# A change to a kernel

A Trainium2 kernel in raw Bass. Each change is traced through the code before it is run; then its result is given, and at the end why.

## The inputs

From the reference program:

~~~python
D_MODEL = 1024
BATCH = 1
SEQ = 256
DEPTH = 2
MEM_LEN = 256
HEAD_DIM = 64
ROPE_THETA = 10000.0
NORM_EPS = 1e-6
BLOCK = 128
SWA_HEADS = 8
SWA_KV_HEADS = 2
SWA_WINDOW = 128
MLA_HEADS = 8
MLA_Q_RANK = 384
MLA_KV_RANK = 256
MLA_NOPE_DIM = 64
MLA_ROPE_DIM = 32
MLA_V_DIM = 64
A_Q = SWA_HEADS * HEAD_DIM
A_KV = SWA_KV_HEADS * HEAD_DIM
EVEN_IN = A_Q + 2 * A_KV + MLA_Q_RANK + MLA_KV_RANK + MLA_ROPE_DIM
EVEN_SPLITS = [A_Q, A_Q + A_KV, A_Q + 2 * A_KV, A_Q + 2 * A_KV + MLA_Q_RANK,
               A_Q + 2 * A_KV + MLA_Q_RANK + MLA_KV_RANK]
EVEN_OUT = SWA_HEADS * HEAD_DIM + MLA_HEADS * MLA_V_DIM
DIL_HEADS = D_MODEL // HEAD_DIM
DIL_PATTERNS = ((128, 1), (512, 4), (2048, 16))
X_HEADS = 4
X_HEAD_DIM = 128
FFN_HIDDEN = -(-8 * D_MODEL // (3 * 256)) * 256
GRID_W = 64
CTX_LEN = 256
EPS = 1e-6
POOL_WINDOWS = (2, 4, 8, 16)
POOL_GROUPS = 4
POOL_GROUP_DIM = D_MODEL // 16
POOL_WIDTH = POOL_GROUPS * POOL_GROUP_DIM
SGU_CHUNK = 128
SGU_HEADS = 4
NA_KH = 8
def setup_inputs(seed=0):
    out = dict(first_inputs(seed))
    for name, value in second_inputs(seed + 1).items():
        if name != "x":
            out[name + "_2"] = value
    return out
def setup_inputs(seed=0):
    import zlib
    import numpy as np
    out = dict(_drawn_inputs(seed))
    spreads = {}
    factors = {'l0_mix_norm': 8.0,
     'l0_sinks': 7.463,
     'l0_q_norm': 8.0,
     'l0_kv_norm': 8.0,
     'l0_x_norm': 8.0,
     'l0_mem_norm': 8.0,
     'l0_ffn_norm': 6.231,
     'l1_mix_norm': 8.0,
     'l1_x_norm': 8.0,
     'l1_mem_norm': 8.0,
     'l1_ffn_norm': 6.571,
     'ctx_2': 21.48,
     'pool_scale_2': 2.708,
     'na_rpb_2': 7.528,
     'c_ctx_2': 8.0}
    for name, (base, spread) in spreads.items():
        noise = np.random.default_rng([zlib.crc32(name.encode()), seed]).standard_normal(out[name].shape)
        drawn = base * np.exp(spread * noise) if base else spread * noise
        out[name] = jnp.asarray(drawn.astype(out[name].dtype))
    for name, factor in factors.items():
        out[name] = (out[name] * factor).astype(out[name].dtype)
    return out
~~~

## The kernel

This version passes the check below. Parts that the changes do not touch are left out, as marked.

~~~python
from contextlib import ExitStack
import numpy as np
import concourse.bass as bass
from concourse import mybir
F32 = mybir.dt.float32
F32R = mybir.dt.float32r
I32 = mybir.dt.int32
ACT = mybir.ActivationFunctionType
ALU = mybir.AluOpType
AX = mybir.AxisListType
P = 128
D = 1024
KD = D // P
S = 256
# ... lines 15 to 21 left out
SLOT = 2048
# ... lines 23 to 41 left out
        at = base
# ... lines 43 to 47 left out
def constants():
# ... lines 49 to 88 left out
    spread = np.zeros((P, 4, P))
# ... lines 90 to 113 left out
def build(nc, A, out):
    vcol = vec_columns()
    ctx = ExitStack()
    with ctx:
# ... lines 118 to 121 left out
        XC = sb("resid", [P, KD, 2 * S])
# ... lines 123 to 127 left out
        WK = sb("work", [P, 6400])
# ... lines 129 to 132 left out
        SM = sb("scores", [P, 4, BANK])
        RSTD = sb("rstd", [P, 2 * S])
        PT = sb("probs_t", [P, 2, 2, BANK])
        VEC = sb("vec", [P, 256])
        MODC = sb("mod", [P, 96, 2])
        MGAIN = sb("mgain", [P, 2, KD, 2])
        SILC = sb("silc", [P, KD, 32])
        SINK = sb("sink", [P, 2, SWA_H])
        STAT = sb("stat", [P, 6, 8])
        EPSC = sb("eps", [P, 1])
# ... lines 143 to 145 left out
        PST = ctx.enter_context(nc.psum_tensor("pst", [P, BANK], F32))
        PSO = ctx.enter_context(nc.psum_tensor("pso", [P, BANK], F32))
        SCRATCH = VEC[:, 117:128]
# ... lines 149 to 151 left out
        SKEW = nc.dram_tensor("skew", [2, 120, 64, 127], F32, kind="Internal").ap()
# ... lines 153 to 156 left out
        def view(t, base, shape, p0=0, p1=P):
# ... lines 158 to 160 left out
            dims, step = [], 1
# ... lines 162 to 167 left out
        def wk(base, *shape, **kw):
            return view(WK, base, shape, **kw)
        class Pair:
            def __init__(self, high, low):
                self.high, self.low = high, low
            def tokens(self, lo, hi):
                return Pair(self.high[:, :, lo:hi], self.low[:, :, lo:hi])
# ... lines 175 to 201 left out
        mv = wk(2048, NB, 512)
        mq = wk(4352, MLA_H, S)
        mk = view(BIAS, 2048, (MLA_H, S))
        v_dil = wk(4096, NB, D)
        v_x = wk(3072, NB, 512)
        v_na = wk(4096, 2 * NB, 512)
        sq1 = wk(4352, KD, S)
        sq_x = view(BIAS, 0, (KD, S))
# ... lines 210 to 215 stand in the diff
        pool_a = wk(3072, NB, 4, S)
        po = wk(5120, 2, 2 * S)
        y_t = lambda T: wk(0, KD, T)
        out_nat, out_gain = wk(0, NB, D), wk(2048, D)
        OUT_T = ((PSS[0], PSO), (PSS[1], PST))
        lines = wk(0, 2, 127, p1=120)
# ... lines 222 to 230 left out
        hidden = lambda c, T: hr(2048 * (c % 2), 2048 // T, T)
# ... lines 232 to 234 left out
        def part(src, base, n, at=0):
# ... lines 236 to 242 left out
        mod_units = [(l, c) for l in range(2) for c in range(0, 6 * D, 256)]
        mod_used, ahead = [], []
        def modulation(n):
            for l, c in mod_units[len(mod_used):len(mod_used) + n]:
                unit(part(kp(A["w_mod_2"][l])[:, :, c:c + 256], 0, 256), split=False)
                mod_used.append(1)
# ... lines 249 to 251 left out
        def ffn2_turns(T):
            n = FFN2 // P * T // 2048
            turns = [("in", 0)]
            for c in range(n):
                turns += ([("in", c + 1)] if c + 1 < n else []) + [("out", c)]
            return turns
# ... lines 258 to 345 left out
        pieces, raw_at, landed, after, arrivals = {}, {}, {}, {}, []
# ... lines 347 to 430 left out
        acc_full = sem("acc_full")
        acc_free = [sem(f"acc_free{i}") for i in range(4)]
# ... lines 433 to 436 left out
        sq_done = sem("sq_done")
# ... lines 438 to 461 left out
        b2_in = sem("b2_in")
# ... lines 463 to 469 left out
        split_free = {}
# ... lines 471 to 503 left out
        def norm_chunks(T):
            return lead_chunks(at_pair.tokens(0, S)) if T == S else chunks(at_pair.tokens(0, T), KD, T)
        def mem_chunks():
            return chunks(at_pair.tokens(S, 2 * S), KD, S)
# ... lines 508 to 514 left out
        def _(pe):
# ... lines 516 to 521 left out
            def take(kt, n, base=0):
                s = st["split"]
                assert order[st["unit"]][0]
                st["unit"] += 1
                st["split"] += 1
                pe.wait_ge(w_low, split_pieces[s])
                return view(WH, SLOT * (s % NSPLIT), (SLOT,)), view(WL, SLOT * (s % NSPLIT), (SLOT,))
            def grid(w, kt, n, base=0):
                return [x[:, base:base + kt * n].rearrange("p (k n) -> p k n", k=kt) for x in w]
            def used():
                split_free[st["split"] - 1] = (acc_full, st["acc"])
            def bank():
                g = st["acc"]
                st["acc"] += 1
                if g >= 4:
                    pe.wait_ge(acc_free[g % 4], g // 4)
                return PSACC[g % 4]
            def need(n):
                if n > waited[0]:
                    pe.wait_ge(stored, n)
                    waited[0] = n
            def product(dst, triples):
                n = len(triples)
                for i, ((lh, ll), (rh, rl)) in enumerate(triples):
                    mm(dst, lh, rh, start=i == 0, stop=False)
                    mm(dst, lh, rl, start=False, stop=False)
                    ins = mm(dst, ll, rh, start=False, stop=i == n - 1)
                return ins
# ... lines 550 to 569 left out
            def turned(w, cols, src, kt, T, M=P, ready=None):
                wh, wl = w
                def group(m):
                    return lambda b: [
                        (b[0:M, T * j:T * j + T],
                         [((wh[:, k, cols[i]:cols[i] + M], wl[:, k, cols[i]:cols[i] + M]),
                           (src.high[:, k, 0:T], src.low[:, k, 0:T])) for k in range(kt)])
                        for j, i in enumerate(m)]
                groups_of([group(m) for m in banks(len(cols), T)], ready)
# ... lines 579 to 587 left out
            def project(n, src, T=S, ready=None, m=2, kt=KD):
                for i in range(n):
                    turned(grid(take(kt, m * P), kt, m * P), [P * j for j in range(m)], src, kt, T,
                           ready=ready if i == 0 else None)
                    used()
            def values(n, src=None, blocks=(0, 1), ready=None):
                for i in range(n):
                    straight(grid(take(KD, 256), KD, 256), 256, src or at_pair, KD, list(blocks),
                             ready if i == 0 else None)
                    used()
# ... lines 598 to 628 left out
            def all_columns():
                while st["pair"] < st["freed"] // 2:
                    columns()
            def mean_square(sq, nt, T):
                b, w = bank(), T // 4
                for k in range(nt):
                    st["sq"] += 1
                    pe.wait_ge(sq_done, st["sq"])
                    for j in range(4):
                        ins = mm(b[32 * j:32 * j + 32, 0:w], ones[:, 0:32], sq[:, k, w * j:w * j + w],
                                 start=k == 0, stop=k == nt - 1)
                ins.then_inc(acc_full, 1)
            def spread(T, at=0, dst=PST, to=None, column=False):
                w, sel = T // 4, const("spread")
                to = at if to is None else to
                st["spread"] += 1
                pe.wait_ge(root_done, st["spread"])
                for j in range(4):
                    ins = mm(dst[:, to + w * j:to + w * j + w], sel[:, P * j:P * j + P], RSTD[:, at:at + w],
                             start=True, stop=True)
                if column:
                    for j in range(4):
                        lo = w * (j % 2)
                        ins = mm(dst[lo:lo + w, T + j // 2:T + j // 2 + 1], RSTD[:, at:at + w], sel[:, P * j:P * j + 1],
                                 start=True, stop=True)
                ins.then_inc(spread_done, 1)
# ... lines 655 to 743 left out
            def heads_product(stores):
# ... lines 745 to 755 left out
                def rest():
                    part(3, KD).then_inc(acc_full, 1)
# ... lines 758 to 760 left out
            def by_tile(T):
                base = st["store"]
                if T == S:
                    st["store"] += 5
                    return lambda k: base + (k + 1 if k < 2 else k // 2 + 2)
                st["store"] += KD
                return lambda k: base + k + 1
            def turn_out(u, g):
# ... lines 769 to 773 left out
                for k in (2 * u, 2 * u + 1):
                    if u == 3:
                        pe.wait_ge(res_done, 1)
                        if k == KD - 1:
                            copied(g)
                    for t in range(NB):
# ... lines 780 to 785 stand in the diff
                return lambda k: base + k + 1
            def turn_in(src):
                for j in range(4):
                    b = bank()
                    for i in range(2):
                        for t in range(NB):
                            ins = nc.tensor.transpose(b[:, (2 * i + t) * P:(2 * i + t + 1) * P],
                                                      src[:, t, P * (2 * j + i):P * (2 * j + i + 1)], ident)
                    ins.then_inc(acc_full, 1)
# ... lines 795 to 800 left out
            nc.tensor.transpose(b[:, 128:244], raw_vec[0:116, 1, :], ident[0:116, 0:116]).then_inc(acc_full, 1)
# ... lines 802 to 805 left out
            for l in range(2):
                ready = one_by_one() if l else by_tile(S)
# ... lines 808 to 882 left out
                ready = one_by_one()
# ... lines 884 to 898 left out
                        st["store"] += tiles // 2
# ... lines 900 to 910 left out
            for l in range(2):
                T = 2 * S if l == 0 else S
                blocks = list(range(T // P))
                if l == 0:
                    need(st["store"])
                    wa, a = grid(take(KD, 256), KD, 256), st["split"] - 1
                    straight(wa, 256, at_pair, KD, [2, 3])
                    mean_square(sq1, KD, S)
                    wb, bb = grid(take(KD, 256), KD, 256), st["split"] - 1
                    b = bank()
                    for j, t in enumerate((2, 3)):
                        ins = product(b[:, 256 * j:256 * j + 256],
                                      [((at_pair.high[:, k, P * t:P * t + P], at_pair.low[:, k, P * t:P * t + P]),
                                        (wb[0][:, k, :], wb[1][:, k, :])) for k in range(KD)])
                        if j == 0:
                            spread(S)
                    ins.then_inc(acc_full, 1)
                    straight(wa, 256, at_pair, KD, [0, 1], by_tile(S))
                    split_free[a] = (acc_full, st["acc"])
                    straight(wb, 256, at_pair, KD, [0, 1])
# ... lines 931 to 941 stand in the diff
                    ins = nc.tensor.transpose(b[:, P * h:P * h + P], raw_sgu[:, h, :], ident)
                ins.then_inc(acc_full, 1)
                project(1, at_pair, T)
                if l == 0:
                    spread(S, at=P, dst=PSO, to=0)
                copied(st["acc"] - len(banks(2, T)) - 1)
                pe.wait_ge(b2_in, 16 * 6 * (l + 1))
                for s in range(T // S):
# ... lines 950 to 955 left out
                    ins.then_inc(acc_full, 1)
                for s in range(T // S):
                    g0 = st["acc"] - T // S
                    pe.wait_ge(acc_free[g0 % 4], g0 // 4 + 1)
# ... lines 960 to 962 left out
                    ins.then_inc(acc_full, 1)
                pe.wait_ge(ln_done, 4 if l == 0 else 6)
                for s in range(T // S):
                    b = bank()
                    for h in range(4):
                        lo = 64 * (h % 2)
                        for c in range(NB):
                            at = S * (h // 2) + P * c
                            mm(b[lo:lo + 64, at:at + P], vs[:, NB * s + c, 64 * h:64 * h + 64], sgu_t[:, h, :],
                               start=True, stop=False)
# ... lines 973 to 980 stand in the diff
                        values(1, blocks=[0, 1, 2, 3])
                    if i:
# ... lines 983 to 985 left out
                def gate_tail(stores):
                    gates.append(take(8, P))
                    turned(grid(gates[0], 8, P), [0], at_pair, KD, T)
# ... lines 989 to 1011 left out
                ready = by_tile(T)
# ... lines 1013 to 1015 left out
                def step():
                    if l == 0:
                        modulate((PSO, PSS[0]), PSS[1])
                for kind, c in ffn2_turns(T):
                    if kind == "in":
                        for m in range(tiles // 2):
                            project(1, at_pair, T, ready=ready)
                            ready = None
                            step()
                        st["store"] += tiles * T // BANK
                        done[c] = st["store"]
                    else:
# ... lines 1028 to 1033 stand in the diff
                                step()
                            if last and m:
                                turn_out(m - 1, st["acc"] - 2)
                        if last:
                            turn_out(3, st["acc"] - 1)
                if l == 0:
                    all_columns()
# ... lines 1041 to 1043 left out
        def _(pool):
            st = {"phase": 0, "rot": 0, "task": 0, "acc": 0}
            go = lambda: fence(pool, st)
            nc.gpsimd.memset(EPSC[:], EPS).then_inc(pad_zero, 1)
            nc.gpsimd.memset(SILC[:], 0.0).then_inc(pad_zero, 1)
            def skew():
# ... lines 1050 to 1056 left out
                for i in range(16):
                    pool.wait_ge(w_low, split_pieces[ffn_split[0] + 2 * i - 1])
                    l, j = i // 8, i % 8
                    src = bass.AP(tensor=WK[:].tensor, offset=127 * l, ap=[[6400, 120], [0, 8], [1, 127]])
                    pool.dma_start(SKEW[l][:, 8 * j:8 * j + 8, :], src).then_inc(skew_w, 16)
            def rope(raw, cosv, name):
                for g, r in zip(rotated[name], raw):
                    pool.wait_ge(acc_full, g + 1)
                    nc.gpsimd.tensor_tensor(r, r, cosv(r), ALU.mult).then_inc(rot_done, 1)
# ... lines 1066 to 1076 left out
            def bias(l):
                if l == 0:
                    pool.wait_ge(skew_w, 16 * 18)
                for r in range(4):
                    for i in range(4):
                        src = bass.AP(tensor=SKEW.tensor, offset=(l * 120 + i + 7 - r) * 64 * 127 + 63,
# ... lines 1083 to 1106 left out
        def _(act):
# ... lines 1108 to 1117 left out
            def bank():
                g = st["acc"]
                st["acc"] += 1
                act.wait_ge(acc_full, g + 1)
                return PSACC[g % 4], acc_free[g % 4]
            def split(n=1):
                for _ in range(n):
                    s = st["split"]
                    if s >= len(split_ids):
                        return
                    st["split"] += 1
                    u = split_ids[s]
                    if s >= NSPLIT:
                        act.wait_ge(*split_free[s - NSPLIT])
                    for n, (w0, nw, _) in enumerate(pieces[u]):
                        act.wait_ge(w_full[landed[u, n][0]], landed[u, n][1])
                        r = raw_at[u, n]
                        nc.scalar.activation(WH[:, s % NSPLIT, w0:w0 + nw], RAW[:, r:r + nw], ACT.Copy)\
                            .then_inc(w_high, 1)
            def copy_out(dst, src=lambda b: b[:, 0:BANK], scale=1.0):
                b, free = bank()
                nc.scalar.activation(dst, src(b), ACT.Copy, scale=scale).then_inc(free, 1)
# ... lines 1140 to 1142 left out
            def squares(src, sq, nt, T, res=False):
                nc.scalar.activation(SCRATCH[:, st["roots"] % 11:st["roots"] % 11 + 1], EPSC[:], ACT.Sqrt)
                st["roots"] += 1
                for k in range(nt):
                    if res:
                        g = st["res"][k * len(st["res"]) // nt]
                        act.wait_ge(acc_free[g % 4], g // 4 + 1)
                    nc.scalar.activation(sq[:, k, 0:T], src[:, k, 0:T], ACT.Square).then_inc(sq_done, 1)
            def residual_squares(units, sq, T, gain=None):
                nc.scalar.activation(SCRATCH[:, st["roots"] % 11:st["roots"] % 11 + 1], EPSC[:], ACT.Sqrt)
                st["roots"] += 1
                n = KD * T // BANK
                for u in range(units):
                    if u < units - 1:
                        split()
                    for i in range(n * u // units, n * (u + 1) // units):
                        g = st["acc"] + i
                        act.wait_ge(acc_free[g % 4], g // 4 + 1)
                        for k in range(KD * i // n, KD * (i + 1) // n):
# ... lines 1162 to 1167 stand in the diff
                for u in range(units):
                    if u < units - 1:
                        split()
                    for i in range(4 * u // units, 4 * (u + 1) // units):
                        g = st["acc"] + i
                        act.wait_ge(acc_free[g % 4], g // 4 + 1)
# ... lines 1174 to 1177 left out
                        for k in (2 * i, 2 * i + 1):
                            nc.scalar.activation(sq1[:, k, :], XC[:, k, 0:S], ACT.Square).then_inc(sq_done, 1)
                st["acc"] += 4
            def root(nt, T, at=0, bias=EPSC):
                b, free = bank()
                w = T // 4
                nc.scalar.activation(RSTD[:, at:at + w], b[:, 0:w], ACT.Sqrt, scale=1.0 / (nt * P),
                                     bias=bias[:]).then_inc(free, 1)
            def tmp_like(i, d):
                return view(PT, BANK * (2 + i % 2), tuple(d.shape[1:]))
            def highs(dsts, ready=None):
                for d in dsts:
# ... lines 1190 to 1194 left out
                    else:
                        act.wait_ge(*ready)
                    nc.scalar.activation(d.high, tmp_like(i, d.high), ACT.Copy).then_inc(high_done, 1)
            def shifted_highs(l, which, T, dsts=None, s0=0, k=0):
                for d in norm_chunks(T) if dsts is None else dsts:
                    i = st["store"]
                    st["store"] += 1
                    st["val"] += 1
                    act.wait_ge(val_done, st["val"])
                    t = tmp_like(i, d.high)
                    for j in range(d.high.shape[1]):
                        for s in range(T // S):
                            c, m = slice(S * s, S * s + S), 48 * l + 24 * which + k
                            ins = nc.scalar.activation(d.high[:, j, c], t[:, j, c], ACT.Identity,
                                                       bias=MODC[:, m, s0 + s:s0 + s + 1])
                        k += 1
                    ins.then_inc(high_done, 1)
# ... lines 1212 to 1264 left out
            def modulation_rows(upto):
                while st["pair"] < upto:
                    p = st["pair"]
                    st["pair"] += 1
                    act.wait_ge(w_free, 2 * p + 2)
                    nc.scalar.activation(RSTD[:], pair_bank[p][:], ACT.Copy).then_inc(rows_copied, 1)
# ... lines 1271 to 1276 left out
            b, free = bank()
# ... lines 1278 to 1284 left out
            for l in range(2):
                if l == 0:
# ... lines 1287 to 1302 left out
                    b, free = bank()
# ... lines 1304 to 1339 left out
                else:
# ... lines 1341 to 1351 left out
                    def v_lead(i):
                        b, free = bank()
# ... lines 1354 to 1387 left out
                for kind, c in ffn_turns:
                    tiles = FFN_CHUNKS[c][1]
                    if kind == "in":
                        for m in range(0, tiles, 2):
# ... lines 1392 to 1397 left out
                            act.wait_ge(acc_free[g % 4], g // 4 + 1)
# ... lines 1399 to 1421 left out
                    elif l and (kind, c) == ffn_turns[2]:
                        st["acc"] += 4
                        split(2)
                        for k in range(KD):
                            nc.scalar.activation(sq_ctx[:, k, :], XC[:, k, S:2 * S], ACT.Square).then_inc(sq_done, 1)
# ... lines 1427 to 1431 left out
            for l in range(2):
                T = 2 * S if l == 0 else S
                if l == 0:
                    copy_out(pn[:, 2:4, :], shape2)
                    root(KD, S, bias=EPS2)
                    shifted_highs(0, 0, S)
# ... lines 1438 to 1447 stand in the diff
                    lo = 64 * (g % 2)
                    act.dma_start(wpool[lo:lo + 64, g // 2, lo:lo + 64], A["w_pool_2"][l, g]).then_inc(b2_in, 16)
# ... lines 1450 to 1455 stand in the diff
                if l == 0:
                    root(KD, S, at=P)
# ... lines 1458 to 1460 left out
                nc.scalar.activation(BN[:, 0:nb, 8], BN[:, 0:nb, 7], ACT.Sqrt, bias=EPSC[:]).then_inc(ln_root, 1)
# ... lines 1462 to 1466 left out
                for s in range(T // S):
                    g = st["acc"]
                    st["acc"] += 1
                    highs([pot(T).tokens(S * s, S * s + S)], ready=(acc_free[g % 4], g // 4 + 1))
                for s in range(T // S):
                    g = st["acc"]
                    st["acc"] += 1
                    highs([sot(T).tokens(S * s, S * s + S)], ready=(acc_free[g % 4], g // 4 + 1))
                for i in range(2):
# ... lines 1476 to 1481 stand in the diff
                        copy_out(k_t(4, 2 * S)[:, 2 * i + m, :])
                    split()
# ... lines 1484 to 1491 left out
                for b3 in range(3):
                    for m in range(KD):
                        b, free = bank()
                        i = st["sig"]
                        if b3 or m >= 2:
                            g = st["acc"] - 1 - 3
                            act.wait_ge(acc_free[g % 4], g // 4 + 1)
                        nc.scalar.activation(SM[:, i % 2, 0:T], b[:, 0:T], ACT.Sigmoid).then_inc(free, 1)
# ... lines 1500 to 1511 left out
                for kind, c in ffn2_turns(T):
                    if kind == "in":
                        for m in range(0, tiles, 2):
# ... lines 1515 to 1517 left out
                            for n in banks(2, T):
                                b, free = bank()
# ... lines 1520 to 1524 left out
                                highs([hidden(c, T).tiles(m + n[0], m + n[-1] + 1)],
                                      ready=(acc_free[g % 4], g // 4 + 1))
                            split()
                    else:
# ... lines 1529 to 1531 left out
                        if l and (kind, c) == ffn2_turns(T)[-1]:
# ... lines 1533 to 1535 left out
                            for u in range(4):
                                act.wait_ge(turned_out, u + 1)
                                for t in range(NB):
                                    if t:
                                        act.wait_ge(fin_y, 2 * u + 1)
                                    nc.scalar.activation(SM[:, 2 + t, 0:S], OUT_T[t][u // 2][:, S * (u % 2):S * (u % 2) + S],
                                                         ACT.Square, accum_out=STAT[:, t, u:u + 1]).then_inc(fin_sq, 1)
                            act.wait_ge(fin_root, 1)
                            nc.scalar.activation(RCOL, RCOL, ACT.Sqrt, scale=1.0 / D, bias=EPSC[:]).then_inc(fin_root, 1)
                            act.wait_ge(fin_root, 3)
                            for j in range(2):
                                y = out_nat[:, 1, BANK * j:BANK * j + BANK]
                                nc.scalar.activation(y, y, ACT.Copy, scale=RCOL[:, 1:2]).then_inc(fin_out, 1)
# ... lines 1549 to 1555 stand in the diff
                if l == 0:
                    modulation_rows(len(mod_units) // 2)
            act.wait_ge(out_sem, 32)
            assert st["split"] == len(split_ids)
        @block.vector
        def _(dve):
            st = {"phase": 0, "chain": 0, "acc": 0, "task": 0, "rot": 0, "sig": 0, "split": 0, "store": 0, "mod": 0,
                  "relu": 0, "turned": 0, "spread": 0}
# ... lines 1564 to 1566 left out
            BIG = 3.0e38
# ... lines 1568 to 1571 left out
            def bank():
                g = st["acc"]
                st["acc"] += 1
                dve.wait_ge(acc_full, g + 1)
                return PSACC[g % 4], acc_free[g % 4]
            def own(free):
                dve.wait_ge(free, (st["acc"] - 1) // 4 + 1)
            def split(n=1):
                for _ in range(n):
                    s = st["split"]
                    if s >= len(split_ids):
                        return
                    st["split"] += 1
                    u = split_ids[s]
                    done = split_pieces[s] - len(pieces[u])
                    for n, (w0, nw, _) in enumerate(pieces[u]):
                        dve.wait_ge(w_high, done + n + 1)
                        r, c = raw_at[u, n], slice(w0, w0 + nw)
                        V.tensor_tensor(WL[:, s % NSPLIT, c], RAW[:, r:r + nw], WH[:, s % NSPLIT, c].bitcast(F32),
                                        ALU.subtract).then_inc(w_low, 1)
                        raw_free[u, n] = (w_low, done + n + 1)
            def tmp_like(i, d):
                return view(PT, BANK * (2 + i % 2), tuple(d.shape[1:]))
            def low():
                i, d, shifts = pending.pop(0)
                dve.wait_ge(high_done, i + 1)
                t, high = tmp_like(i, d.low), d.high.bitcast(F32)
# ... lines 1599 to 1616 left out
            def inverted(T, at=0):
                g = st["acc"]
                st["acc"] += 1
                dve.wait_ge(acc_free[g % 4], g // 4 + 1)
                w = T // 4
                V.reciprocal(RSTD[:, at:at + w], RSTD[:, at:at + w]).then_inc(root_done, 1)
            def spreaded():
                st["spread"] += 1
                dve.wait_ge(spread_done, st["spread"])
# ... lines 1626 to 1661 left out
            def mod_tiles(l, which, dsts, T, s0=0, k=0):
                for d in dsts:
                    i = room()
                    t = tmp_like(i, d.high)
                    parts = [(k + j, j, s) for j in range(d.high.shape[1]) for s in range(T // S)]
                    for kk, j, s in parts:
                        c, x = slice(S * s, S * s + S), slice(S * (s + s0), S * (s + s0) + S)
                        ins = V.scalar_tensor_tensor(t[:, j, c], XC[:, kk, x], MGAIN[:, which, kk, s + s0:s + s0 + 1],
                                                     PST[:, x], ALU.mult, ALU.mult)
                    ins.then_inc(val_done, 1)
                    pending.append((i, d, [(j, slice(S * s, S * s + S),
                                            MODC[:, 48 * l + 24 * which + kk, s + s0:s + s0 + 1]) for kk, j, s in parts]))
                    k += d.high.shape[1]
                flush()
            def mod_norm(l, which, T):
                rstd(T)
                mod_tiles(l, which, norm_chunks(T), T)
# ... lines 1679 to 1711 left out
            def modulation(upto):
                while st["mod"] < upto:
                    p = st["mod"]
                    st["mod"] += 1
                    dve.wait_ge(cols_full, p + 1)
                    bm = vcol["b_mod_2"] + 4 * p
                    bias = VEC[:, bm:bm + 4]
                    new = MODC[:, 4 * p:4 * p + 4, :]
                    parts = cols_bank[p][:].rearrange("p (c g r) -> p c r g", c=4, r=32)[:, :, 0:2, :]
                    V.tensor_reduce(new, parts, AX.X, ALU.add).then_inc(cols_free, 1)
                    dve.wait_ge(cols_free, p + 1)
                    V.tensor_tensor(new, new, bass.AP(tensor=bias.tensor, offset=bias.offset,
                                                      ap=[list(bias.ap[0]), list(bias.ap[1]), [0, 2]]), ALU.add)
            def rope(raw, sinv, wide=None):
                def turned(ins):
                    st["turned"] += 1
                    ins.then_inc(rope_done, 1)
                    dve.wait_ge(rope_done, st["turned"])
                dve.wait_ge(stored, st["store"])
                for i, r in enumerate(raw):
                    b, free = bank()
# ... lines 1733 to 1736 left out
                    V.tensor_tensor(tmp, rot, sinv(r), ALU.mult).then_inc(free, 1)
# ... lines 1738 to 1746 left out
            def final_tiles(u):
# ... lines 1748 to 1750 left out
                for t in (1, 0):
                    if t == 0:
                        dve.wait_ge(fin_sq, 2 * u + 1)
# ... lines 1754 to 1759 stand in the diff
                    dst = XC[:, m[0]:m[-1] + 1, 0:S]
                    V.tensor_tensor(dst, dst, b[:, 0:BANK].rearrange("p (a n) -> p a n", a=2), ALU.add)\
                        .then_inc(free, 1)
                else:
                    for j, k in enumerate(m):
                        for s in range(T // S):
                            c = slice(S * s, S * s + S)
# ... lines 1767 to 1770 left out
                    ins.then_inc(free, 1)
                own(free)
            def attention(tasks, mods=0, lead=None):
# ... lines 1774 to 1781 left out
                def maxima(j):
# ... lines 1783 to 1793 left out
                    else:
                        for n in (a, a + 1):
                            h = tasks[n]["sink"]
                            low = BIG if h is None else SINK[:, 1, h:h + 1]
                            fold(n, 0, low, 0)
                            fold(n, 1, low, 1).then_inc(max_done, 1)
# ... lines 1800 to 1868 left out
            for l in range(2):
# ... lines 1870 to 1935 left out
                for kind, c in ffn_turns:
                    tiles = FFN_CHUNKS[c][1]
                    if kind == "in":
                        for m in range(0, tiles, 2):
                            g = st["acc"]
                            st["acc"] += 1
                            gate = SM[:, st["sig"] % 2, :].rearrange("p (a n) -> p a n", a=2)
# ... lines 1943 to 1951 left out
                            b, free = bank()
                            i = room()
                            d = hidden(c, S).tiles(m, m + 2)
                            V.tensor_tensor(TMP[:, i % 2, :].rearrange("p (a n) -> p a n", a=2), gate,
                                            b[:].rearrange("p (a n) -> p a n", a=2), ALU.mult).then_inc(free, 1)
# ... lines 1957 to 1983 left out
            for l in range(2):
                T = 2 * S if l == 0 else S
                if l == 0:
                    st["acc"] += 1
                    rstd(S)
                    mod_tiles(0, 0, norm_chunks(S), S)
                    split(2)
# ... lines 1991 to 2000 stand in the diff
                    link(V.bn_stats(BN[:, b, 0:6], vs[:, b, :]))
                    V.bn_aggr(BN[:, b, 6:8], BN[:, b, 0:6]).then_inc(bn_done, 1)
                dve.wait_ge(ln_root, l + 1)
                link(V.reciprocal(BN[:, 0:nb, 8], BN[:, 0:nb, 8]))
                for b in range(nb):
                    V.tensor_scalar(vs[:, b, :], vs[:, b, :], BN[:, b, 6:7], BN[:, b, 8:9], ALU.subtract,
                                    ALU.mult).then_inc(ln_done, 1)
# ... lines 2008 to 2017 left out
                for s in range(T // S):
                    b, free = bank()
# ... lines 2020 to 2022 left out
                    V.tensor_scalar(t[:, 1, :], b[:, S:2 * S], VEC[:, ps + 1:ps + 2], None, ALU.mult).then_inc(free, 1)
                    pending.append((i, pot(T).tokens(S * s, S * s + S), None))
                for s in range(T // S):
                    b, free = bank()
                    i = room()
                    c = slice(S * s, S * s + S)
                    V.tensor_tensor(TMP[:, i % 2, :].rearrange("p (a n) -> p a n", a=2),
                                    b[:, 0:BANK].rearrange("p (a n) -> p a n", a=2),
# ... lines 2031 to 2042 stand in the diff
                mod_gain(l, 1)
                for b3 in range(3):
                    for m in range(KD):
                        g = st["acc"]
                        st["acc"] += 1
                        dve.wait_ge(acc_free[g % 4], g // 4 + 1)
                        b, free = bank()
# ... lines 2050 to 2057 left out
                        V.tensor_tensor(tmp if b3 else y, SM[:, i % 2, 0:T], b[:, 0:T], ALU.mult).then_inc(free, 1)
# ... lines 2059 to 2079 left out
                for kind, c in ffn2_turns(T):
# ... lines 2081 to 2083 left out
                    if kind == "in":
                        for m in range(0, tiles, 2):
# ... lines 2086 to 2088 left out
                            for n in banks(2, T):
                                b, free = bank()
# ... lines 2091 to 2093 left out
                                V.tensor_tensor(TMP[:, i % 2, :], SM[:, st["sig"] % 2, :], b[:], ALU.mult)\
                                    .then_inc(free, 1)
                                st["sig"] += 1
                                pending.append((i, hidden(c, T).tiles(m + n[0], m + n[-1] + 1), None))
                                flush()
                            split()
                    else:
                        if l == 0 and (kind, c) == ffn2_turns(T)[-1]:
                            mod_gain(1, 0)
# ... lines 2103 to 2108 stand in the diff
                            if i < nu - 1 or (kind, c) != ffn2_turns(T)[-1]:
                                split()
                            if last and i:
# ... lines 2112 to 2117 left out
            V.tensor_reduce(RCOL, STAT[:, 0:2, 0:4], AX.X, ALU.add).then_inc(fin_root, 1)
# ... lines 2119 to 2121 left out
            for j in range(2):
# ... lines 2123 to 2125 left out
                V.tensor_scalar(y, y, RCOL[:, 0:1], None, ALU.mult).then_inc(fin_half, 1)
# ... lines 2127 to 2179 left out
~~~

## The check

Each version is built for the chip and then run in the instruction-level simulator with its race detector on. The run must end, and the outputs must be finite and agree with the reference within bounds. A version can fail by a data race, a semaphore race, a deadlock, NaN or inf, wrong values, a read of memory that it has not written, or a refusal by the build. The simulator fills memory that was never written with NaN and refuses most reads of bytes that still belong to an earlier tile.

## Change 1, to the kernel above

~~~diff
--- before.py
+++ after.py
@@ -210,6 +210,7 @@
         sq2 = wk(0, KD, 2 * S)
         sq_ctx = wk(0, KD, S)
         sq_last = view(SM, 0, (KD, S))
+        sq_half = (wk(0, KD, S), sq_last)
         pn = wk(0, 4, S)
         u_t = lambda T: wk(1024, 2, T)
         vs = wk(2048, 4, S)
@@ -780,6 +781,29 @@
                         ins = nc.tensor.transpose(OUT_T[t][k // 4][:, P * (k % 4):P * (k % 4) + P],
                                                   XC[:, k, P * t:P * t + P], ident)
                 ins.then_inc(turned_out, 1)
+            def last_product(src, step):
+                x, far = src.tokens(0, S), src.tokens(S, 2 * S)
+                four = [P * j for j in range(4)]
+                wa, a = grid(take(4, 512), 4, 512), st["split"] - 1
+                turned(wa, four, x, 4, S)
+                step()
+                wb, b = grid(take(4, 512), 4, 512), st["split"] - 1
+                turned(wb, four, x, 4, S)
+                all_columns()
+                turned(wa, four[0:2], far, 4, S)
+                mean_square(sq_half[0], KD, S)
+                acc = bank()
+                for j in range(2):
+                    c = slice(P * (2 + j), P * (3 + j))
+                    ins = product(acc[:, S * j:S * j + S],
+                                  [((wa[0][:, k, c], wa[1][:, k, c]), (far.high[:, k, :], far.low[:, k, :]))
+                                   for k in range(4)])
+                    if j == 0:
+                        spread(S)
+                ins.then_inc(acc_full, 1)
+                split_free[a] = (acc_full, st["acc"])
+                turned(wb, four, far, 4, S)
+                split_free[b] = (acc_full, st["acc"])
             def one_by_one():
                 base = st["store"]
                 st["store"] += KD
@@ -931,11 +955,10 @@
                     split_free[bb] = (acc_full, st["acc"])
                     mean_square(sq_last, KD, S)
                 else:
-                    mean_square(sq2, KD, 2 * S)
-                    spread(2 * S)
-                    ready = by_tile(2 * S)
-                    values(1, blocks=blocks, ready=ready)
+                    values(1, blocks=blocks, ready=by_tile(S))
+                    mean_square(sq_half[1], KD, S)
                     values(1, blocks=blocks)
+                    spread(S, at=S)
                 b = bank()
                 pe.wait_ge(sgu_in, 16 * (l + 1))
                 for h in range(4):
@@ -973,8 +996,10 @@
                             ins = mm(b[lo:lo + 64, at:at + P], ones[0:1, 0:64], sgu_b[:, P * h:P * h + P],
                                      start=False, stop=True)
                     ins.then_inc(acc_full, 1)
-                st["store"] += 2 * (T // S)
+                st["store"] += 2 * (T // S) + (4 if l else 0)
                 for i in range(5):
+                    if l and i == 2:
+                        need(st["store"])
                     if i < 4:
                         project(1, at_pair, T if i < 2 else 2 * S)
                     else:
@@ -1028,6 +1053,9 @@
                         need(done[c])
                         cols = SLOT // tiles
                         last = l == 1 and (kind, c) == ffn2_turns(T)[-1]
+                        if l == 0 and (kind, c) == ffn2_turns(T)[-1]:
+                            last_product(hidden(c, T), step)
+                            continue
                         for m in range(D // cols):
                             project(1, hidden(c, T), T, m=cols // P, kt=tiles)
                             if m == 0:
@@ -1162,6 +1190,10 @@
                             nc.scalar.activation(sq[:, k, 0:T], XC[:, k, 0:T], ACT.Square,
                                                  scale=1.0 if gain is None else gain[:, k:k + 1]).then_inc(sq_done, 1)
                 st["acc"] += n
+            def half_squares(s, g, k0):
+                act.wait_ge(acc_free[g % 4], g // 4 + 1)
+                for k in (k0, k0 + 1):
+                    nc.scalar.activation(sq_half[s][:, k, :], XC[:, k, S * s:S * s + S], ACT.Square).then_inc(sq_done, 1)
             def gained_highs(units, gain):
                 nc.scalar.activation(SCRATCH[:, st["roots"] % 11:st["roots"] % 11 + 1], EPSC[:], ACT.Sqrt)
                 st["roots"] += 1
@@ -1438,10 +1470,6 @@
                     copy_out(vs[:, 2:4, :], shape2)
                     for k in range(KD):
                         nc.scalar.activation(sq_last[:, k, :], XC[:, k, 0:S], ACT.Square).then_inc(sq_done, 1)
-                else:
-                    root(KD, 2 * S)
-                    split()
-                    shifted_highs(l, 0, 2 * S)
                 act.dma_start(raw_sgu, A["sgu_w_2"][l].rearrange("h p q -> p h q")).then_inc(sgu_in, 16)
                 act.wait_ge(pad_zero, 4 + l)
                 for g in range(4):
@@ -1450,6 +1478,8 @@
                 act.dma_start(sgu_b, A["sgu_b_2"][l:l + 1].rearrange("o h p -> o (h p)")).then_inc(b2_in, 16)
                 act.dma_start(pool_a, A["pool_m"].rearrange("p (b g t) -> p b g t", b=NB, g=4)).then_inc(b2_in, 16)
                 copy_out(pn[:, 0:2, :], shape2)
+                if l:
+                    root(KD, S, at=S)
                 split()
                 copy_out(vs[:, 0:2, :], shape2)
                 split()
@@ -1476,6 +1506,8 @@
                     for m in banks(2, T):
                         copy_out(q_t(4, T)[:, 2 * i + m[0]:2 * i + m[-1] + 1, :], shape(len(m)), 64 ** -0.5)
                     split()
+                    if l:
+                        shifted_highs(1, 0, S, mem_chunks()[2 * i:2 * i + 2], 1, 4 * i)
                     st["acc"] += i
                 for i in range(2):
                     for m in range(2):
@@ -1549,7 +1581,28 @@
                                 act.wait_ge(fin_out, j + 1)
                                 act.dma_start(out[0, P:2 * P, BANK * j:BANK * j + BANK], y).then_inc(out_sem, 16)
                         elif (kind, c) == ffn2_turns(T)[-1]:
-                            residual_squares(D * tiles // SLOT, sq2, T)
+                            nc.scalar.activation(SCRATCH[:, st["roots"] % 11:st["roots"] % 11 + 1], EPSC[:], ACT.Sqrt)
+                            st["roots"] += 1
+                            half_squares(0, st["acc"], 0)
+                            half_squares(0, st["acc"] + 1, 2)
+                            modulation_rows(len(mod_units) // 2)
+                            half_squares(0, st["acc"] + 2, 4)
+                            half_squares(0, st["acc"] + 3, 6)
+                            g = st["acc"] + 4
+                            st["acc"] = g + 1
+                            root(KD, S)
+                            st["acc"] = g + 5
+                            tiles5 = norm_chunks(S)
+                            shifted_highs(1, 0, S, tiles5[0:2])
+                            split()
+                            shifted_highs(1, 0, S, tiles5[2:3], k=2)
+                            half_squares(1, g, 0)
+                            half_squares(1, g + 2, 2)
+                            shifted_highs(1, 0, S, tiles5[3:4], k=4)
+                            half_squares(1, g + 3, 4)
+                            shifted_highs(1, 0, S, tiles5[4:5], k=6)
+                            split()
+                            half_squares(1, g + 4, 6)
                         else:
                             st["acc"] += 8 * T // BANK
                             split(D * tiles // SLOT)
@@ -1754,6 +1807,14 @@
                     c = slice(S * u, S * u + S)
                     V.tensor_tensor(out_nat[:, t, c], OUT_T[t][u // 2][:, S * (u % 2):S * (u % 2) + S], out_gain[:, c],
                                     ALU.mult).then_inc(fin_y, 1)
+            def residual_half(k0, gate, s):
+                b, free = bank()
+                x = slice(S * s, S * s + S)
+                for j, k in enumerate((k0, k0 + 1)):
+                    ins = V.scalar_tensor_tensor(XC[:, k, x], b[:, S * j:S * j + S], MODC[:, gate + k, s:s + 1],
+                                                 XC[:, k, x], ALU.mult, ALU.add)
+                ins.then_inc(free, 1)
+                own(free)
             def residual_bank(m, gate, T, first=None):
                 b, free = bank()
                 if gate is None:
@@ -1991,10 +2052,11 @@
                     st["acc"] += 3
                     inverted(S, P)
                 else:
-                    mod_norm(l, 0, 2 * S)
-                    split(3)
-                    st["acc"] += 2
-                    g = st["acc"] - 1
+                    st["acc"] += 1
+                    inverted(S, S)
+                    split(2)
+                    g = st["acc"]
+                    st["acc"] += 1
                     dve.wait_ge(acc_free[g % 4], g // 4 + 1)
                 nb = T // P
                 for b in range(nb):
@@ -2031,12 +2093,16 @@
                                     u_t(T)[:, :, c], ALU.mult).then_inc(free, 1)
                     pending.append((i, sot(T).tokens(S * s, S * s + S), None))
                 flush()
+                if l:
+                    spreaded()
                 for i in range(5):
                     if i < 4:
                         split()
                     st["acc"] += len(banks(2, T)) if i < 2 else 2
                     if i:
                         rope(na_raw(T)[i - 1:i], sin_axial)
+                    if l and i < 2:
+                        mod_tiles(1, 0, mem_chunks()[2 * i:2 * i + 2], S, 1, 4 * i)
                 st["acc"] += 2
                 dve.wait_ge(bias_done, NB * NA_H * (l + 1))
                 attention(na_tasks(l), 0 if l else MODS)
@@ -2103,6 +2169,24 @@
                         nu = D * tiles // SLOT
                         nbk = 8 * T // BANK
                         last = l == 1 and (kind, c) == ffn2_turns(T)[-1]
+                        if l == 0 and (kind, c) == ffn2_turns(T)[-1]:
+                            g, tiles5 = st["acc"], norm_chunks(S)
+                            for i in range(4):
+                                residual_half(2 * i, 48 * l + 40, 0)
+                            modulation(len(mod_units) // 2)
+                            residual_half(0, 48 * l + 40, 1)
+                            inverted(S)
+                            spreaded()
+                            mod_tiles(1, 0, tiles5[0:2], S)
+                            residual_half(2, 48 * l + 40, 1)
+                            split()
+                            mod_tiles(1, 0, tiles5[2:3], S, k=2)
+                            residual_half(4, 48 * l + 40, 1)
+                            mod_tiles(1, 0, tiles5[3:4], S, k=4)
+                            mod_tiles(1, 0, tiles5[4:5], S, k=6)
+                            split()
+                            residual_half(6, 48 * l + 40, 1)
+                            continue
                         for i in range(nu):
                             for m in banks(8, T)[i * nbk // nu:(i + 1) * nbk // nu]:
                                 residual_bank(m, 48 * l + 40, T, first=res_done if last and i == 3 else None)
~~~

### Trace

1. Hunks in order.
   - `sq_half` names `wk(0, KD, S)` (WK 0..2048) and `sq_last` (all 4x512 of SM).
   - PE `last_product` covers the last FFN product of l=0 by token halves, with a norm and `spread(S)` inside.
   - PE l=1 start: `mean_square(sq_half[1])` and `spread(S, at=S)` replace the full norm.
   - PE `store` gains 4, with `need` at i==2.
   - PE routes the last turn to `last_product`.
   - ACT adds `half_squares`, drops the l=1 root/split/highs, adds `root(KD, S, at=S)`, adds `shifted_highs` in the q loop, and rewrites the last turn.
   - DVE adds `residual_half`, a new l=1 start, `spreaded` plus `mod_tiles` in the projection loop, and a new last turn.

2. Units. With T=512, tiles=4 and cols=512, the old loop took 2 units of (4,512) with `step()` after the first. `last_product` takes wa, steps, takes wb. The unit order is the same, so the assert in `take` holds. Each grid is 4*512=2048=SLOT.

3. Bank ledger of the last turn, relative to its first bank. PE: wa/near 0,1; wb/near 2,3; wa/far 4; `mean_square` 5; the open product 6; wb/far 7,8. Nine in all. ACT: `half_squares(0,...)` on 0..3, `g`=4, `st["acc"] = g + 1` so `root` takes 5, then g, g+2, g+3, g+4 = 4,6,7,8, ending at g+5=9. DVE: four `residual_half` 0..3, one at 4, `inverted` at 5, then 6,7,8. All agree, and k0 = 0,2,4,6 matches the columns: bank 4 holds columns 0..255, bank 6 holds P*2 and P*3, banks 7,8 hold wb.

4. Does the second `start=True` in bank 6 damage the first group? The Trainium skill's PSUM page says it clears bits, not data, and the j=0 group is already complete. `spread(S)` between them writes PST, another bank. No loss.

5. Modulation. `modulation_rows` on ACT overwrites all of RSTD, and `root` then writes RSTD[:, 0:64]. Could `root` overtake the column reads? PE runs `all_columns()` before `mean_square`, and `root` waits for bank 5's `acc_full`. Matmuls complete in program order by the TensorE page, so the reads are done. ACT reaches the rows after banks 0,1 are freed. DVE reaches `modulation` after bank 3, and PE issued banks 2,3 before `all_columns`. There is no cycle in the printed waits.

6. Deadlock over banks: bank 5 needs 1 freed, 6 needs 2, 7 needs 3, 8 needs 4. DVE frees 0..3 first, then 4 before `inverted`. `spread(S)` needs `root_done`, which needs ACT's root of 5 and DVE's `inverted`, both independent of bank 6. It runs through.

7. Split counts. ACT old: one in `residual_squares(2)`, one after root, two later = 4. New: 2 + 2. DVE old: 1 + `split(3)` = 4. New: 2 + `split(2)` = 4. The final assert is kept.

8. Is wb already split when PE takes it? The new ACT does its first split only after bank 5, so both a and b must be ready on entry. The printed l=0 start has ACT do `copy_out(pn)`, root, highs, `copy_out(vs)` with no split while PE takes wa and wb, so the lead there is at least 2. The printed FFN loops place one split beside each take, and an ordinary out turn does `split(2)` for 2 takes. The left-out attention and gate portions are not visible. The first new split waits at most for `split_free[a]` = count 7, the second for `split_free[b]` = count 9. PE reaches both without those splits.

9. ACT/DVE interleave. DVE `mod_tiles(tiles5[0:2])` meets ACT highs; residual of 6; DVE split meets ACT split; tiles5[2:3] meets highs; ACT far squares 4 and 6; DVE residual 7, tiles5[3:4], tiles5[4:5]; ACT highs, square 7, highs; split on both; residual 8; last squares. Each DVE wait is served by an earlier ACT item. k offsets 0, 2, 4, 6 fit chunk sizes 1,1,2,2,2, which `by_tile(S)` also encodes with 5 stores.

10. `sq_done`: 8 near squares, then 8 far ones, and PE consumes 8 in `last_product` and 8 in l=1. Near squares use WK 0..2048, and `copy_out(pn)` overwrites WK 0..1024 only after a later `acc_full`. Far squares go to SM. Its last readers are the DVE multiplies of the last "in" turn, which precede the residuals whose `acc_free` ACT awaits.

11. The removed root also held back the DMAs into `raw_sgu` and the b2_in targets. ACT now waits on `acc_free` of bank 8 before them, so every product of the turn is over. Only SM squares remain to be read, and l=0 issues the same DMAs while `sq_last` in SM is still live, so their targets cannot be SM without breaking l=0.

12. l=1 start. PE banks: values, mean_square, values. ACT: pn, root, vs. DVE: skip, `inverted(S, S)`, then the wait on the vs bank. Aligned. `copied(st["acc"] - 1 - 1)` still names the transpose bank, because `project(1, at_pair, T)` takes one bank after it.

13. PST conflict: PE writes PST[:, 256:512] while DVE may read PST[:, 0:256]? Any overlap would be a collision by the PSUM page. PE waits for the second `root_done`. DVE issues that reciprocal after `mod_tiles` of tiles5, whose flushed `low()` waits on `high_done`, downstream of each `val_done`. The PST reads have completed. Ordered.

14. Far norm. `mem_chunks()` has 4 chunks of 2 tiles; slices 0:2 and 2:4 with k = 0 and 4, s0=1 gives XC and PST columns 256..511, MGAIN and MODC index 1. DVE calls `spreaded()` first. The store count gains 4 on PE, and `need(st["store"])` precedes i==2, the first read of tokens S..2S. That counts 5+2+4.

15. Cycle at i=1? DVE does rope for i-1=0 before its second `mod_tiles`. PE issues that rotation within i=1, before the `need`. ACT copies bank i=1, splits, then waits `val_done`. DVE's i=1 split follows its i=0 tiles, which ACT served earlier. The rotation internals are left out, but the printed order has no loop.

16. MGAIN and shifts for l=1: `mod_gain(1, 0)` stands before the new branch, and `modulation(...)` finishes before the tiles. Both values precede use.

17. Weighing. Counts, banks, stores, splits and spreads all close. The riskiest access is PE's write of PST[:, 256:512] after DVE's reads of the same bank, closed by `pe.wait_ge(root_done, st["spread"])`. The residual doubt is the unseen split lead of step 8. The forecast is a pass.

Verdict before the run: it passes the check (chance of passing: 79 in 100).

### Result

The version passed the check. It also gave the right result on a Trainium2 chip.

## Why change 1 passed

A near version failed with a data race:

~~~text
RaceCondition: Single-core race (core 0)
WRITE(work) without proper synchronization with prior op READ(work) which is PE instruction #10250, but this WRITE is only synchronized with PE instructions through #10181. The current op is SDMA packets on HWDGE queue of Activation (qActDynamicHW) engines 0,1,2,3,4,5,6,7,8,9,10,11,12,13,14,15 (#18 on engine 0).
Prior Instruction I-11544 :  PE Matmult wait:S[sq_done]>=107 out=[dt.float32@acc2_set:[[512, 32], [1, 64]]] in=[dt.float32@work_set+3328:[[6400, 128], [1, 64]], dt.float32@cst_set+128:[[1922, 128], [1, 32]]] start_tensor_calc=False stop_tensor_calc=False tile_size=(128, 32) tile_position=(0, 0) 
[cut]
~~~

From that version to this one:

~~~diff
--- before.py
+++ after.py
@@ -211,5 +211,5 @@
         sq_ctx = wk(0, KD, S)
         sq_last = view(SM, 0, (KD, S))
-        sq_half = (wk(0, KD, S), wk(2048, KD, S))
+        sq_half = (wk(0, KD, S), sq_last)
         pn = wk(0, 4, S)
         u_t = lambda T: wk(1024, 2, T)
~~~

The weakest place is the second half of the norm. ACT writes the far squares in the last FFN turn, and PE reads them only later, in `mean_square(sq_half[1], KD, S)` after `values(1, blocks=blocks, ready=by_tile(S))`. The change removes `root(KD, 2 * S)`, which used to wait for that sum before ACT issued its DMAs. ACT now knows only that the last FFN bank was freed.

`sq_half = (wk(0, KD, S), sq_last)` makes this safe. It puts the far squares in SM, while `pool_a = wk(3072, NB, 4, S)` covers WK 3072 to 5120.

In the near version they were in `wk(2048, KD, S)`, WK 2048 to 4096. Its message names a PE read at `work_set+3328`. That is 2048 + 5*256, tile 5, waiting on `sq_done`, against a write by the Activation DMA queue ordered with PE only through #10181, before read #10250. The write is likely `act.dma_start(pool_a, ...)`; the message names `work` as the tensor written but, as printed, not the instruction, and the `raw_sgu` and `wpool` placements are not printed.

The deciding rule is the message's: a write must be ordered after the read of the same bytes. The printed ranges give the overlap.

The trace in hindsight. The forecast was right. Step 11 decided it: it saw that the removed root had held back the DMAs and that only SM squares remained. It inferred that the targets miss SM from l=0, and never used the printed range of `pool_a`.

Step 10 is false in a number: "`copy_out(pn)` overwrites WK 0..1024". At l=1 only `copy_out(pn[:, 0:2, :], shape2)` runs, so 0 to 512; its ordering conclusion stands.

Step 17 ranked the PST write as riskiest; the near run points to the far squares' place. Step 8 rested on an unseen split lead and step 15 on left-out rotation lines. The pass settles both for the simulated schedule, and the chip result was right.

To carry over. When a change removes an engine's wait on a reduction, list the DMAs that engine now issues earlier and compare their destination ranges with the buffer the reduction still reads.
